# A change to a kernel

A Trainium2 kernel in Tile. Each change is traced through the code before it is run; then its result is given, and at the end why.

## The inputs

From the reference program:

~~~python
D_MODEL = 1024
BATCH = 1
SEQ = 512
DEPTH = 2
HEAD_DIM = 64
ATT_HEADS = 6
CONV_GROUPS = 4
RWKV_HEADS = 6
ATT_W = ATT_HEADS * HEAD_DIM
CONV_W = CONV_GROUPS * HEAD_DIM
RWKV_W = RWKV_HEADS * HEAD_DIM
D_MIX = ATT_W + CONV_W + RWKV_W
DIFF_HALF = HEAD_DIM // 2
CONV_K = 3
DECAY_LORA = 64
ICLR_LORA = 64
GATE_LORA = 128
RWKV_SPLITS = (RWKV_W, RWKV_W, RWKV_W, DECAY_LORA, ICLR_LORA, GATE_LORA)
RWKV_COLS = 3 * RWKV_W + DECAY_LORA + ICLR_LORA + GATE_LORA
N_IN = 3 * ATT_W + 3 * CONV_W + RWKV_COLS
D_FF = 4 * D_MODEL
Q_BLOCK = 128
NORM_EPS = 1e-6
GN_EPS = 64e-5
kernel_name = 'hymba_diffattn_shortconv_rwkv7'
_drawn_inputs = setup_inputs
def setup_inputs(seed: int = 0) -> dict:
    key = jax.random.key(seed)
    ks = iter(jax.random.split(key, 32))
    f32 = jnp.float32
    nrm = lambda shape, scale: jax.random.normal(next(ks), shape, f32) * scale
    uni = lambda shape: jax.random.uniform(next(ks), shape, f32)
    L = DEPTH
    return {
        'x': nrm((BATCH, SEQ, D_MODEL), 1.0),
        'norm_mix_g': 1.0 + nrm((L, D_MODEL), 0.02),
        'w_in': nrm((L, D_MODEL, N_IN), D_MODEL ** -0.5),
        'lam_q1': nrm((L, DIFF_HALF), 0.1),
        'lam_k1': nrm((L, DIFF_HALF), 0.1),
        'lam_q2': nrm((L, DIFF_HALF), 0.1),
        'lam_k2': nrm((L, DIFF_HALF), 0.1),
        'subln_g': 1.0 + nrm((L, HEAD_DIM), 0.02),
        'conv_w': nrm((L, CONV_K, CONV_W), CONV_K ** -0.5),
        'shift_mu': uni((L, RWKV_COLS)),
        'rwkv_w0': -6.0 + 5.0 * uni((L, RWKV_W)),
        'rwkv_w_up': nrm((L, DECAY_LORA, RWKV_W), 0.1 * DECAY_LORA ** -0.5),
        'rwkv_a0': nrm((L, RWKV_W), 0.1),
        'rwkv_a_up': nrm((L, ICLR_LORA, RWKV_W), 0.5 * ICLR_LORA ** -0.5),
        'rwkv_g_up': nrm((L, GATE_LORA, RWKV_W), GATE_LORA ** -0.5),
        'rwkv_k_k': 0.85 + nrm((L, RWKV_W), 0.02),
        'rwkv_k_a': 1.0 + nrm((L, RWKV_W), 0.02),
        'rwkv_r_k': nrm((L, RWKV_HEADS, HEAD_DIM), 0.1),
        'lnx_g': 1.0 + nrm((L, RWKV_W), 0.02),
        'lnx_b': nrm((L, RWKV_W), 0.02),
        'w_out': nrm((L, D_MIX, D_MODEL), D_MIX ** -0.5),
        'norm_mlp_g': 1.0 + nrm((L, D_MODEL), 0.02),
        'w_mlp_up': nrm((L, D_MODEL, D_FF), D_MODEL ** -0.5),
        'w_mlp_down': nrm((L, D_FF, D_MODEL), D_FF ** -0.5),
        'final_norm_g': 1.0 + nrm((D_MODEL,), 0.02),
    }
def setup_inputs(seed=0):
    import zlib
    import numpy as np
    out = dict(_drawn_inputs(seed))
    spreads = {}
    factors = {'lam_q1': 4.0,
     'subln_g': 4.887,
     'rwkv_w_up': 8.0,
     'rwkv_a0': 3.852,
     'rwkv_k_k': 5.642,
     'rwkv_k_a': 6.025,
     'lnx_g': 8.0,
     'lnx_b': 7.828,
     'final_norm_g': 2.87}
    for name, (base, spread) in spreads.items():
        noise = np.random.default_rng([zlib.crc32(name.encode()), seed]).standard_normal(out[name].shape)
        drawn = base * np.exp(spread * noise) if base else spread * noise
        out[name] = __import__('jax').numpy.asarray(drawn.astype(out[name].dtype))
    for name, factor in factors.items():
        out[name] = (out[name] * factor).astype(out[name].dtype)
    return out
~~~

## The kernel

This version passes the check below.

~~~python
import math
from contextlib import ExitStack
import numpy as np
import concourse.bass as bass
import concourse.tile as tile
from concourse import mybir
from concourse._compat import with_exitstack
F32 = mybir.dt.float32
F32R = mybir.dt.float32r
BF16 = mybir.dt.bfloat16
I32 = mybir.dt.int32
AF = mybir.ActivationFunctionType
ALU = mybir.AluOpType
AX = mybir.AxisListType
PSUM = bass.MemoryType.PSUM
L = 2
D = 1024
S = 512
P = 128
NK = D // P
NB = S // P
C = 64
NCH = S // C
HD = 64
ATT_H = 6
EPS = 1e-6
GN_EPS = 64e-5
NG_IN = 26
NG_OUT = 8
NG_UP = 32
NG_DN = 32
K_ORD = (0, 5, 3, 1, 6, 4, 2, 7)
K_EARLY = 6
INV_LAG = 0
ORDER = "R0 A0 C0 R0 R1 A0 R0 A1 C1 R1 R2 A1 R1 A2 O0 O2 R2 A2 O4 O6 R2"
NG = NG_IN + NG_OUT + NG_UP + NG_DN
C_GMIX, C_GMLP, C_SUB, C_CONV, C_MU = 0, 8, 16, 17, 23
C_A0, C_KK, C_KA, C_RK, C_LG, C_LB = 34, 37, 40, 43, 46, 49
N_PRM = 52
K_ID, K_TRI, K_CENT, K_BONE, K_GM, K_LV = 0, 128, 256, 384, 512, 640
K_M16 = K_LV + C
K_CAUS = K_M16 + C
K_BO2 = K_CAUS + 128
N_CST = K_BO2 + 2
def _constants():
    c = np.zeros((P, N_CST), np.float32)
    i = np.arange(P)
    same = (i[:, None] // C) == (i[None, :] // C)
    c[:, K_ID:K_ID + P] = np.eye(P)
    c[:, K_TRI:K_TRI + P] = np.where(same & (i[:, None] <= i[None, :]), -math.exp(-0.5), 0.0)
    c[:, K_CENT:K_CENT + P] = np.eye(P) - np.where(same, 1.0 / HD, 0.0)
    c[:, K_BONE:K_BONE + P] = same
    s = (i % C)[:, None]
    t = np.arange(C)[None, :]
    c[:, K_GM:K_GM + C] = s < t
    c[:, K_GM + C:K_GM + 2 * C] = s <= t
    m = 16
    c[:, K_LV:K_LV + C] = (s // (2 * m) == t // (2 * m)) & ((s // m) % 2 == 0) & ((t // m) % 2 == 1)
    c[:, K_M16:K_M16 + C] = s // m == t // m
    c[:, K_CAUS:K_CAUS + P] = np.where(i[None, :] <= i[:, None], 0.0, -3.0e38)
    c[:, K_BO2] = i < C
    c[:, K_BO2 + 1] = i >= C
    return c
@with_exitstack
def tile_trunk(ctx: ExitStack, tc: tile.TileContext, xT, wts, prm_d, cst_d, lora_d, gup_d, lam_d, fin_d, out):
    nc = tc.nc
    act, dve, pool, pe = nc.scalar, nc.vector, nc.gpsimd, nc.tensor
    cp = ctx.enter_context(tc.tile_pool(name="cp", bufs=1))
    wp = ctx.enter_context(tc.tile_pool(name="wp", bufs=2))
    ps = ctx.enter_context(tc.tile_pool(name="ps", bufs=2, space=PSUM))
    dp = ctx.enter_context(tc.tile_pool(name="dp", bufs=2, space=bass.MemoryType.DRAM))
    def psum(tag, bufs, name):
        return ps.tile([P, 512], F32, tag=tag, bufs=bufs, name=name)
    x = [cp.tile([P, S], F32, tag=f"x{j}", name=f"x{j}") for j in range(NK)]
    xv = xT.rearrange("(j p) s -> j p s", p=P)
    for j in range(NK):
        nc.sync.dma_start(x[j], xv[j])
    prm = [cp.tile([P, N_PRM], F32, tag=f"prm{l}", name=f"prm{l}") for l in range(L)]
    for l in range(L):
        nc.scalar.dma_start(prm[l], prm_d[l])
    cst = cp.tile([P, N_CST], F32, tag="cst", name="cst")
    nc.scalar.dma_start(cst, cst_d)
    fin = cp.tile([P, NK], F32, tag="fin", name="fin")
    nc.scalar.dma_start(fin, fin_d)
    lamr = cp.tile([P, L, 2, 2, 32], F32, tag="lamr", name="lamr")
    nc.scalar.dma_start(lamr.rearrange("p a b c d -> p (a b c d)"),
                        lam_d.unsqueeze(0).to_broadcast([P, L * 128]))
    ident = cst[:, K_ID:K_ID + P]
    tri = cst[:, K_TRI:K_TRI + P]
    cent = cst[:, K_CENT:K_CENT + P]
    bone = cst[:, K_BONE:K_BONE + P]
    gmask = cst[:, K_GM:K_GM + P]
    bo2 = cst[:, K_BO2:K_BO2 + 2]
    ones1 = cp.tile([P, 1], F32, tag="ones1", name="ones1")
    dve.memset(ones1, 1.0)
    idb = cp.tile([P, P], BF16, tag="idb", name="idb")
    dve.tensor_copy(idb, ident)
    causb = cp.tile([P, P], BF16, tag="causb", name="causb")
    dve.tensor_copy(causb, cst[:, K_CAUS:K_CAUS + P])
    drv = []
    for l in range(L):
        d = cp.tile([P, 16], F32, tag=f"drv{l}", name=f"drv{l}")
        dve.tensor_scalar(d[:, 0:11], prm[l][:, C_MU:C_MU + 11], -1.0, 1.0, ALU.mult, ALU.add)
        dve.tensor_scalar(d[:, 11:14], prm[l][:, C_KA:C_KA + 3], -1.0, 1.0, ALU.mult, ALU.add)
        li = 0.8 - 0.6 * math.exp(-0.3 * l)
        dve.tensor_scalar(d[:, 14:15], prm[l][:, C_SUB:C_SUB + 1], 1.0 - li, None, ALU.mult)
        drv.append(d)
    lpr = cp.tile([P, L, 2, 32], F32, tag="lpr", name="lpr")
    dve.tensor_tensor(lpr, lamr[:, :, :, 0, :], lamr[:, :, :, 1, :], ALU.mult)
    lsum = cp.tile([P, L, 2], F32, tag="lsum", name="lsum")
    dve.tensor_reduce(lsum, lpr, AX.X, ALU.add)
    lexp = cp.tile([P, L, 2], F32, tag="lexp", name="lexp")
    nlam = cp.tile([P, L], F32, tag="nlam", name="nlam")
    def lam_exp():
        act.activation(lexp.rearrange("p a b -> p (a b)"), lsum.rearrange("p a b -> p (a b)"), AF.Exp)
        for l in range(L):
            li = 0.8 - 0.6 * math.exp(-0.3 * l)
            dve.tensor_tensor(nlam[:, l:l + 1], lexp[:, l, 1:2], lexp[:, l, 0:1], ALU.subtract)
            dve.tensor_scalar(nlam[:, l:l + 1], nlam[:, l:l + 1], 1.0, -li, ALU.mult, ALU.add)
    WB = 3
    def weights(g, k0=0, k1=NK):
        for a in range(k0, k1, 4):
            n = min(4, k1 - a)
            raw = wp.tile([P, 4, P], F32, tag="raw", bufs=WB, name=f"raw{g}_{a}")
            nc.sync.dma_start(raw[:, :n].rearrange("p k c -> p (k c)"), wts[g, :, a * P:(a + n) * P])
            hi = wp.tile([P, 4, P], F32R, tag="whi", bufs=WB, name=f"whi{g}_{a}")
            lo = wp.tile([P, 4, P], F32R, tag="wlo", bufs=WB, name=f"wlo{g}_{a}")
            act.copy(hi[:, :n], raw[:, :n])
            dve.tensor_tensor(lo[:, :n], raw[:, :n], hi[:, :n].bitcast(F32), ALU.subtract)
            for k in range(n):
                yield hi[:, k], lo[:, k]
    last_mm = []
    def mm3(out_ps, w, acts):
        n = len(acts)
        for k, ((whi, wlo), (ahi, alo)) in enumerate(zip(w, acts)):
            pe.matmul(out_ps, whi, ahi, start=(k == 0), stop=False)
            pe.matmul(out_ps, whi, alo, start=False, stop=False)
            ins = pe.matmul(out_ps, wlo, ahi, start=False, stop=(k == n - 1))
            last_mm.append(ins.ins)
    def rsqrt(y, xin, n, mul, add, mx=None):
        xx = cp.tile([P, 24], F32, tag="rsx", bufs=2, name="rsx")[:, :n]
        t = cp.tile([P, 24], F32, tag="rst", bufs=2, name="rst")[:, :n]
        if mx is None:
            dve.tensor_scalar(xx, xin, mul, add, ALU.mult, ALU.add)
        else:
            dve.tensor_scalar(xx, xin, mx, None, ALU.max)
        dve.tensor_scalar(t.bitcast(I32), xx.bitcast(I32), 1, None, ALU.logical_shift_right)
        dve.tensor_scalar(y.bitcast(I32), t.bitcast(I32), -1, 0x5F3759DF, ALU.mult, ALU.add)
        for _ in range(3):
            dve.tensor_tensor(t, y, y, ALU.mult)
            dve.scalar_tensor_tensor(t, t, -0.5, xx, ALU.mult, ALU.mult)
            dve.scalar_tensor_tensor(y, t, 1.5, y, ALU.add, ALU.mult)
    def act_split(hi, lo, src):
        act.copy(hi, src)
        dve.tensor_tensor(lo, src, hi.bitcast(F32), ALU.subtract)
    nrm = {}
    def norm_tile(j, key):
        sq = wp.tile([P, S], F32, tag="sq", bufs=2, name=f"sq{key}_{j}")
        act.activation(sq, x[j], AF.Square)
        if j == 0:
            acc = wp.tile([P, S], F32, tag="acc", bufs=1, name=f"acc{key}")
            nrm[key] = acc
            pool.tensor_copy(acc, sq)
        else:
            pool.tensor_tensor(nrm[key], nrm[key], sq, ALU.add)
    def norm_stat(key, square=False):
        acc = nrm[key]
        pt = psum("rp", 2, f"pss{key}")
        for b in range(NB):
            pe.matmul(pt[:, b:b + 1], acc[:, b * P:(b + 1) * P], ones1, start=True, stop=True)
        r = cp.tile([P, NB], F32, tag="rr", bufs=2, name=f"rr{key}")
        rsqrt(r, pt[:, :NB], NB, 1.0 / D, EPS)
        if square:
            dve.tensor_tensor(r, r, r, ALU.mult)
        rb = psum("rp", 2, f"prb{key}")
        for b in range(NB):
            pe.matmul(rb[:, b * P:(b + 1) * P], r[:, b:b + 1].to_broadcast([P, P]), ident, start=True, stop=True)
        rs = cp.tile([P, S], F32, tag="rs", bufs=1, name=f"rs{key}")
        act.copy(rs, rb)
        return rs
    def scaled(j, gcol, key):
        hi = cp.tile([P, S], F32R, tag=f"ahi{j}", name=f"ahi{key}_{j}")
        lo = cp.tile([P, S], F32R, tag=f"alo{j}", name=f"alo{key}_{j}")
        act.activation(hi, x[j], AF.Identity, scale=gcol)
        dve.scalar_tensor_tensor(lo, x[j], gcol, hi.bitcast(F32), ALU.mult, ALU.subtract)
        return hi, lo
    def head_stat(prod, key, tag, bufs):
        pt = psum(tag, bufs, f"phs{key}")
        for b in range(NB):
            pe.matmul(pt[:, 2 * b:2 * b + 2], prod[:, b * P:(b + 1) * P], bo2, start=True, stop=True)
        return pt[:, :2 * NB]
    def head_bcast(r, key, tag, bufs):
        rb = psum(tag, bufs, f"phb{key}")
        rw = cp.tile([P, 2 * NB, HD], F32, tag="rw", bufs=2, name=f"rw{key}")
        act.copy(rw, r.unsqueeze(2).to_broadcast([P, 2 * NB, HD]))
        for b in range(NB):
            pe.transpose(rb[:, b * P:(b + 1) * P], rw[:, 2 * b:2 * b + 2].rearrange("p h f -> p (h f)"), ident)
        return rb
    for j in range(NK):
        norm_tile(j, "m0")
    acts = [scaled(j, prm[0][:, C_GMIX + j:C_GMIX + j + 1], "m0") for j in range(NK)]
    for l in range(L):
        pr = prm[l]
        dr = drv[l]
        wbase = l * NG
        key = f"m{l}"
        with ExitStack() as mx:
            mp = mx.enter_context(tc.tile_pool(name=f"mp{l}", bufs=1))
            lor = mp.tile([P, 2, 384], F32, tag="pT", bufs=1, name=f"lor{l}")
            nc.scalar.dma_start(lor, lora_d[l])
            gup = mp.tile([P, 384], F32, tag="gup", name=f"gup{l}")
            nc.scalar.dma_start(gup, gup_d[l])
            rs = None
            def proj(g, name):
                nonlocal rs
                pt = psum("mm", 2, f"pj{l}_{g}")
                mm3(pt, weights(wbase + g), acts)
                if rs is None:
                    rs = norm_stat(key)
                return pt
            def tmp(name, tag="tp", bufs=6):
                return mp.tile([P, S], F32, tag=tag, bufs=bufs, name=f"{name}_{l}")
            def shifted(g, n, out, name):
                pt = proj(g, name)
                p = mp.tile([P, S + 1], F32, tag="pe1", bufs=2, name=f"p{name}_{l}")
                dve.memset(p[:, 0:1], 0.0)
                dve.tensor_tensor(p[:, 1:], pt, rs, ALU.mult)
                d = tmp(f"d{name}")
                act.activation(d, p[:, 1:], AF.Identity, scale=dr[:, n:n + 1])
                dve.scalar_tensor_tensor(out, p[:, :S], pr[:, C_MU + n:C_MU + n + 1], d, ALU.mult, ALU.add)
                return out
            zwa = shifted(24, 9, tmp("zwa"), "wa")
            th = tmp("th")
            act.activation(th[:C], zwa[:C], AF.Tanh)
            dve.memset(th[C:C + 1], 1.0)
            sg = mp.tile([P, NB, 384], F32, tag="sg", name=f"sg{l}")
            for b in range(NB):
                pw = psum("rp", 2, f"pw{l}_{b}")
                pe.matmul(pw[:, :384], th[:C + 1, b * P:(b + 1) * P], lor[:C + 1, 0], start=True, stop=True)
                act.activation(sg[:, b], pw[:, :384], AF.Sigmoid)
            av = []
            for t in range(3):
                pa = psum("rp", 2, f"pa{l}_{t}")
                pe.matmul(pa, lor[C:, 1, t * P:(t + 1) * P], zwa[C:], start=True, stop=True)
                a = mp.tile([P, S], F32, tag="av", bufs=3, name=f"av{l}_{t}")
                act.activation(a, pa, AF.Sigmoid, bias=pr[:, C_A0 + t:C_A0 + t + 1])
                av.append(a)
            zg = shifted(25, 10, tmp("zg"), "g")
            sgd = mp.tile([P, S], F32, tag="sgd", name=f"sgd{l}")
            act.activation(sgd, zg, AF.Sigmoid)
            if l == 0:
                lam_exp()
            mixed = [None] * NK
            def mix_out(j, src):
                hi = cp.tile([P, S], F32R, tag=f"ahi{j}", name=f"mhi{l}_{j}")
                lo = cp.tile([P, S], F32R, tag=f"alo{j}", name=f"mlo{l}_{j}")
                act_split(hi, lo, src)
                mixed[j] = (hi, lo)
            def rwkv_pair(t):
                n = f"{l}_{t}"
                zk = shifted(18 + t, 3 + t, tmp(f"zk{t}"), f"k{t}")
                zr = shifted(15 + t, 0 + t, tmp(f"zr{t}"), f"r{t}")
                zvp = mp.tile([P, C + S], F32, tag="zv", bufs=1, name=f"zv{n}")
                dve.memset(zvp[:, :C], 0.0)
                zv = shifted(21 + t, 6 + t, zvp[:, C:], f"v{t}")
                a = av[t]
                dx = mp.tile([P, NCH, C + 1], F32, tag="dx", name=f"dx{n}")
                di = tmp(f"di{t}")
                pl = psum("rp", 2, f"pl{n}")
                for b in range(NB):
                    pe.matmul(pl[:, b * P:(b + 1) * P], sg[:, b, t * P:(t + 1) * P], tri, start=True, stop=True)
                dve.memset(dx[:, :, 0:1], 1.0)
                act.activation(dx[:, :, 1:], pl.rearrange("p (c s) -> p c s", s=C), AF.Exp)
                act.activation(di, pl, AF.Exp, scale=-1.0)
                dc = mp.tile([P, NCH], F32, tag="dc", bufs=2, name=f"dc{n}")
                pool.tensor_copy(dc, dx[:, :, C])
                sq = tmp(f"ksq{t}")
                kcol = pr[:, C_KK + t:C_KK + t + 1]
                act.activation(sq, zk, AF.Square, scale=kcol)
                st = head_stat(sq, f"k{n}", "rp", 2)
                rk = cp.tile([P, 2 * NB], F32, tag="rk", bufs=2, name=f"rk{n}")
                rsqrt(rk, st, 2 * NB, 1.0, 0.0, mx=1e-24)
                rb = head_bcast(rk, f"k{n}", "rp", 2)
                kkn = tmp(f"kkn{t}")
                dve.scalar_tensor_tensor(kkn, zk, kcol, rb, ALU.mult, ALU.mult)
                t1 = tmp(f"t1{t}")
                act.activation(t1, a, AF.Identity, scale=pr[:, C_KA + t:C_KA + t + 1], bias=dr[:, 11 + t:12 + t])
                k2 = tmp(f"k2{t}")
                pool.tensor_tensor(k2, zk, t1, ALU.mult)
                bb = tmp(f"bb{t}")
                pool.tensor_tensor(bb, kkn, a, ALU.mult)
                pd = tmp(f"pd{t}")
                dve.scalar_tensor_tensor(pd, zr, pr[:, C_RK + t:C_RK + t + 1], k2, ALU.mult, ALU.mult)
                pb = psum("rp", 2, f"pb{n}")
                pe.matmul(pb, bone, pd, start=True, stop=True)
                bon = mp.tile([P, S], F32, tag="bon", bufs=2, name=f"bon{n}")
                dve.tensor_tensor(bon, pb, zv, ALU.mult)
                c3 = lambda ap: ap.rearrange("p (c s) -> p c s", s=C)
                wk = mp.tile([P, NCH, 2, 3, C], F32, tag="wk", bufs=2, name=f"wk{n}")
                bk = mp.tile([P, NCH, 2, C], F32, tag="bk", bufs=1, name=f"bk{n}")
                for h in range(2):
                    r = slice(h * C, (h + 1) * C)
                    dve.scalar_tensor_tensor(wk[r, :, h, 0], c3(kkn)[r], -1.0, dx[r, :, :C], ALU.mult, ALU.mult)
                    pool.tensor_tensor(wk[r, :, h, 2], c3(zr)[r], dx[r, :, 1:], ALU.mult)
                    pool.tensor_tensor(bk[r, :, h], c3(bb)[r], c3(di)[r], ALU.mult)
                    dve.tensor_tensor(bk[r, :, 1 - h], c3(k2)[r], c3(di)[r], ALU.mult)
                vs = mp.tile([P, NCH, 2, HD], F32, tag="vs", bufs=2, name=f"vs{n}")
                pv = psum("rp", 2, f"pv{n}")
                pv2 = psum("rp", 2, f"pw2{n}")
                for b in range(NB):
                    pe.transpose(pv[:, b * P:(b + 1) * P], zvp[:, C + b * P:C + (b + 1) * P], ident)
                    pe.transpose(pv2[:, b * P:(b + 1) * P], zvp[:, b * P:(b + 1) * P], ident)
                q4 = lambda ap: ap.rearrange("p (b h v) -> p b h v", h=2, v=HD)
                dve.tensor_copy(vs[:C, 0::2, 1], q4(pv)[:C, :, 1])
                act.copy(vs[C:, 1::2, 0], q4(pv)[C:, :, 0])
                act.copy(vs[C:, 0::2, 0], q4(pv2)[C:, :, 0])
                dve.tensor_copy(vs[:C, 1:7:2, 1], q4(pv2)[:C, 1:4, 1])
                pv3 = psum("rp", 2, f"pw3{n}")
                pe.transpose(pv3[:C, :P], zvp[:, C + 7 * C:], ident)
                act.copy(vs[:C, 7, 1], pv3[:C, HD:P])
                kb = mp.tile([P, NCH, P], F32, tag="kb", bufs=2, name=f"kb{n}")
                for q in range(2):
                    pk = psum("rp", 2, f"pk{n}_{q}")
                    for i in range(4):
                        pe.transpose(pk[:, i * P:(i + 1) * P],
                                     bk[:, 4 * q + i].rearrange("p a s -> p (a s)"), ident)
                    act.copy(kb[:, 4 * q:4 * q + 4], pk.rearrange("p (c f) -> p c f", f=P))
                nn = mp.tile([P, NCH, C], F32, tag="nn", bufs=1, name=f"nn{n}")
                for q in range(2):
                    for h in range(2):
                        r = slice(h * C, (h + 1) * C)
                        o = slice((1 - h) * C, (2 - h) * C)
                        cs = slice(4 * q, 4 * q + 4)
                        pg = psum("rp", 2, f"pg{n}_{q}_{h}")
                        for i in range(4):
                            c = 4 * q + i
                            pe.matmul(pg[:, i * P:(i + 1) * P], bk[r, c].rearrange("p a s -> p (a s)"),
                                      wk[r, c, h, 0::2], start=True, stop=True)
                        g4 = pg.rearrange("p (c a s) -> p c a s", a=2, s=C)
                        act.copy(nn[r, cs], g4[r, :, 0])
                        dve.tensor_tensor(wk[o, cs, h, 0], g4[o, :, 0],
                                          gmask[o, :C].unsqueeze(1).to_broadcast([C, 4, C]), ALU.mult)
                        dve.tensor_tensor(wk[:, cs, h, 1], g4[:, :, 1],
                                          gmask[:, C:].unsqueeze(1).to_broadcast([P, 4, C]), ALU.mult)
                B = 16
                m16 = cst[:, K_M16:K_M16 + C]
                nm = mp.tile([P, NCH, C], F32, tag="ee", bufs=1, name=f"nm{n}")
                pool.tensor_tensor(nm, nn, m16.unsqueeze(1).to_broadcast([P, NCH, C]), ALU.mult)
                nd = mp.tile([P, NCH, B], F32, tag="nd", bufs=1, name=f"nd{n}")
                dve.tensor_reduce(nd, nm.rearrange("p c (i s) -> p c s i", s=B), AX.X, ALU.add)
                dn = dp.tile([NCH, P, B], F32, tag="dn", bufs=2, name=f"dn{n}")
                nc.sync.dma_start(dn.rearrange("c p s -> p c s"), nd)
                nb = mp.tile([C, B, B], F32, tag="nb", bufs=1, name=f"nb{n}")
                nc.sync.dma_start(nb, dn.rearrange("c (i r) s -> (c i) r s", r=B))
                xb = mp.tile([C, B, B], F32, tag="xb", bufs=1, name=f"xb{n}")
                pool.memset(xb, 0.0)
                pool.memset(xb.rearrange("p r s -> p (r s)")[:, 0::B + 1], 1.0)
                for k in range(B - 1, 0, -1):
                    m = B - k
                    tt = mp.tile([C, B * B // 4], F32, tag="tt", bufs=1, name=f"tt{n}_{k}")
                    t3 = tt[:, :k * m].rearrange("p (r s) -> p r s", s=m)
                    pool.tensor_tensor(t3, nb[:, :k, k:k + 1].to_broadcast([C, k, m]),
                                       xb[:, k:k + 1, k:].to_broadcast([C, k, m]), ALU.mult)
                    pool.tensor_tensor(xb[:, :k, k:], xb[:, :k, k:], t3, ALU.add)
                dm = dp.tile([NCH, P, B], F32, tag="dm", bufs=2, name=f"dm{n}")
                nc.sync.dma_start(dm.rearrange("c (i r) s -> (c i) r s", r=B), xb)
                xd = mp.tile([P, NCH, B], F32, tag="xd", bufs=1, name=f"xd{n}")
                nc.sync.dma_start(xd, dm.rearrange("c p s -> p c s"))
                yield
                x16 = mp.tile([P, NCH, C], F32, tag="x16", bufs=1, name=f"x16_{n}")
                dve.tensor_tensor(x16.rearrange("p c (i s) -> p c i s", s=B),
                                  xd.unsqueeze(2).to_broadcast([P, NCH, C // B, B]),
                                  m16.rearrange("p (i s) -> p i s", s=B).unsqueeze(1).to_broadcast([P, NCH, C // B, B]),
                                  ALU.mult)
                flat = lambda ap: ap.rearrange("p c s -> p (c s)")
                lv = cst[:, K_LV:K_LV + C].unsqueeze(1).to_broadcast([P, NCH, C])
                ee = mp.tile([P, NCH, C], F32, tag="ee", bufs=1, name=f"ee{n}")
                pool.tensor_tensor(ee, nn, lv, ALU.mult)
                yi = mp.tile([P, NCH, C], F32, tag="yi", bufs=1, name=f"yi{n}")
                dve.transpose(flat(yi), flat(x16))
                px = psum("rp", 2, f"px{n}")
                with tc.issue_after(last_mm[-1 - INV_LAG]):
                    for c in range(NCH):
                        for h in range(2):
                            r = slice(h * C, (h + 1) * C)
                            pe.matmul(px[r, c * C:(c + 1) * C], ee[r, c], yi[r, c], start=True, stop=True)
                rt = mp.tile([P, NCH, C], F32, tag="rt", bufs=1, name=f"rt{n}")
                act.copy(rt, c3(px))
                px2 = psum("rp", 2, f"py{n}")
                for c in range(NCH):
                    for h in range(2):
                        r = slice(h * C, (h + 1) * C)
                        pe.matmul(px2[r, c * C:(c + 1) * C], rt[r, c], x16[r, c], start=True, stop=True)
                xi = x16
                dve.tensor_tensor(xi, c3(px2), x16, ALU.add)
                yj = mp.tile([P, NCH, C], F32, tag="yi", bufs=1, name=f"yj{n}")
                dve.transpose(flat(yj), flat(xi))
                px = psum("rp", 2, f"pz{n}")
                H = C // 2
                for c in range(NCH):
                    for h in range(2):
                        u0, u1 = slice(h * C, h * C + H), slice(h * C + H, (h + 1) * C)
                        pe.matmul(px[u1, c * H:(c + 1) * H], nn[u0, c, H:], yj[u0, c, :H], start=True, stop=True)
                rt2 = mp.tile([P, NCH, H], F32, tag="rt", bufs=1, name=f"rt2{n}")
                for h in range(2):
                    u1 = slice(h * C + H, (h + 1) * C)
                    act.copy(rt2[u1], px[u1, :NCH * H].rearrange("p (c s) -> p c s", s=H))
                px2 = psum("rp", 2, f"pzz{n}")
                for c in range(NCH):
                    for h in range(2):
                        u0, u1 = slice(h * C, h * C + H), slice(h * C + H, (h + 1) * C)
                        pe.matmul(px2[u0, c * H:(c + 1) * H], rt2[u1, c], xi[u1, c, H:], start=True, stop=True)
                for h in range(2):
                    u0 = slice(h * C, h * C + H)
                    act.copy(xi[u0, :, H:], px2[u0, :NCH * H].rearrange("p (c s) -> p c s", s=H))
                yield
                py = psum("yy", 1, f"pyy{n}")
                RO = [(slice(0, C), slice(C, P)), (slice(C, P), slice(0, C))]
                for c in range(NCH):
                    pu = psum("rc", 1, f"pu{n}_{c}")
                    for h, (r, o) in enumerate(RO):
                        q = slice(0, P) if c else o
                        pe.matmul(pu[r, 0:C], wk[q, c, h, 0], vs[q, c, h], start=True, stop=True)
                    u = mp.tile([P, HD], F32, tag="u", bufs=2, name=f"u{n}_{c}")
                    dve.tensor_copy(u, pu[:, 0:C])
                    dcol = dc[:, c:c + 1]
                    if 0 < c < NCH - 1:
                        sd = mp.tile([P, HD], F32, tag="sd", bufs=2, name=f"sd{n}_{c}")
                    if c:
                        for h, (r, o) in enumerate(RO):
                            pe.matmul(py[r, c * C:(c + 1) * C], vs[r, c, h], wk[r, c, h, 2], start=True, stop=False)
                            if c < NCH - 1:
                                if h == 0:
                                    dve.tensor_scalar(sd[r], vs[r, c, h], dcol[r], None, ALU.mult)
                                else:
                                    act.activation(sd[r], vs[r, c, h], AF.Identity, scale=dcol[r])
                    for h, (r, o) in enumerate(RO):
                        pe.matmul(pu[r, C:2 * C], xi[r, c], u[r], start=True, stop=True)
                    dve.tensor_copy(vs[:C, c, 0], pu[:C, C:2 * C])
                    act.copy(vs[C:, c, 1], pu[C:, C:2 * C])
                    if c < NCH - 1:
                        for h, (r, o) in enumerate(RO):
                            pe.matmul(pu[r, 2 * C:3 * C], kb[:, c, r], vs[:, c, h], start=True, stop=True)
                        for h, (r, o) in enumerate(RO):
                            if c == 0:
                                dve.tensor_scalar(vs[r, c + 1, h], pu[r, 2 * C:3 * C], dcol[r], None, ALU.mult)
                            else:
                                dve.scalar_tensor_tensor(vs[r, c + 1, h], pu[r, 2 * C:3 * C], dcol[r], sd[r],
                                                         ALU.mult, ALU.add)
                    for h, (r, o) in enumerate(RO):
                        pe.matmul(py[r, c * C:(c + 1) * C], vs[:, c, h], wk[:, c, h, 1], start=(c == 0), stop=True)
                y = tmp(f"y{t}", "ty", 2)
                act.copy(y, py)
                pc = psum("rc", 1, f"pc{n}")
                pe.matmul(pc, cent, y, start=True, stop=True)
                ysq = tmp(f"ysq{t}", "ty", 2)
                act.activation(ysq, pc, AF.Square)
                yc = tmp(f"yc{t}", "mix", 4)
                act.activation(yc, pc, AF.Identity, scale=pr[:, C_LG + t:C_LG + t + 1])
                st = head_stat(ysq, f"y{n}", "rc", 1)
                ry = cp.tile([P, 2 * NB], F32, tag="ry", bufs=2, name=f"ry{n}")
                rsqrt(ry, st, 2 * NB, 1.0 / HD, GN_EPS)
                rb = head_bcast(ry, f"y{n}", "rc", 1)
                dve.tensor_tensor(yc, yc, rb, ALU.mult)
                dve.scalar_tensor_tensor(yc, yc, pr[:, C_LB + t:C_LB + t + 1], bon, ALU.add, ALU.add)
                pgt = psum("rc", 1, f"pgt{n}")
                pe.matmul(pgt, gup[:, t * P:(t + 1) * P], sgd, start=True, stop=True)
                dve.tensor_tensor(yc, yc, pgt, ALU.mult)
                mix_out(5 + t, yc)
            def conv(i):
                pc_ = proj(11 + i, f"c{i}")
                cc = tmp(f"cc{i}", "tc", 2)
                dve.tensor_tensor(cc, pc_, rs, ALU.mult)
                pu_ = proj(13 + i, f"u{i}")
                uu = tmp(f"uu{i}", "tc", 2)
                dve.tensor_tensor(uu, pu_, rs, ALU.mult)
                z = mp.tile([P, S + 2], F32, tag="cz", bufs=1, name=f"cz{l}_{i}")
                dve.memset(z[:, 0:2], 0.0)
                pool.tensor_tensor(z[:, 2:], cc, uu, ALU.mult)
                pb_ = proj(9 + i, f"b{i}")
                bg = tmp(f"bg{i}", "tc", 2)
                dve.tensor_tensor(bg, pb_, rs, ALU.mult)
                tap = lambda j: pr[:, C_CONV + 2 * j + i:C_CONV + 2 * j + i + 1]
                y0 = tmp(f"cy{i}", "mix", 4)
                act.activation(y0, z[:, 0:S], AF.Identity, scale=tap(0))
                dve.scalar_tensor_tensor(y0, z[:, 1:S + 1], tap(1), y0, ALU.mult, ALU.add)
                dve.scalar_tensor_tensor(y0, z[:, 2:S + 2], tap(2), y0, ALU.mult, ALU.add)
                pool.tensor_tensor(y0, y0, bg, ALU.mult)
                mix_out(3 + i, y0)
            def att_pair(t):
                n = f"{l}_{t}"
                pq = proj(t, f"q{t}")
                q = mp.tile([P, S], F32, tag="q", bufs=1, name=f"q{n}")
                dve.scalar_tensor_tensor(q, pq, 32 ** -0.5, rs, ALU.mult, ALU.mult)
                pk = proj(3 + t, f"kk{t}")
                k = mp.tile([P, S], F32, tag="k", bufs=1, name=f"k{n}")
                dve.tensor_tensor(k, pk, rs, ALU.mult)
                pv = proj(6 + t, f"vv{t}")
                vf = tmp(f"vf{t}", "ta", 2)
                dve.tensor_tensor(vf, pv, rs, ALU.mult)
                v = mp.tile([P, NB, P], F32, tag="v", bufs=1, name=f"v{n}")
                pt = psum("at", 2, f"pvt{n}")
                for b in range(NB):
                    pe.transpose(pt[:, b * P:(b + 1) * P], vf[:, b * P:(b + 1) * P], ident)
                act.copy(v, pt.rearrange("p (b f) -> p b f", f=P))
                yield
                osq = tmp(f"osq{t}", "ta", 2)
                os_ = tmp(f"os{t}", "ta", 2)
                koff = (0, 4, 7, 9)
                for h in range(2):
                    pT = mp.tile([P, 10, P], F32, tag="pT", bufs=1, name=f"pT{n}_{h}")
                    for b in range(NB):
                        nk = (b + 1) * P
                        pp = []
                        sm = mp.tile([P, 4], F32, tag="sm4", bufs=4, name=f"sm{n}_{h}_{b}")
                        for e in range(2):
                            r = slice(h * C + e * 32, h * C + e * 32 + 32)
                            sc = psum("at", 2, f"sc{n}_{h}_{b}_{e}")
                            pe.matmul(sc[:, :nk], q[r, b * P:(b + 1) * P], k[r, :nk], start=True, stop=False)
                            pe.matmul(sc[:, b * P:nk], idb, causb, start=False, stop=True)
                            mxx = mp.tile([P, 1], F32, tag="mx", bufs=4, name=f"mx{n}_{h}_{b}_{e}")
                            dve.tensor_reduce(mxx, sc[:, :nk], AX.X, ALU.max, negate=True)
                            p_ = mp.tile([P, S], F32, tag="pp", bufs=3, name=f"pp{n}_{h}_{b}_{e}")
                            act.activation(p_[:, :nk], sc[:, :nk], AF.Exp, bias=mxx, accum_out=sm[:, e:e + 1])
                            pp.append(p_)
                        dve.reciprocal(sm[:, 2:4], sm[:, 0:2])
                        dve.tensor_tensor(sm[:, 3:4], sm[:, 3:4], nlam[:, l:l + 1], ALU.mult)
                        dve.tensor_scalar(pp[0][:, :nk], pp[0][:, :nk], sm[:, 2:3], None, ALU.mult)
                        dve.scalar_tensor_tensor(pp[0][:, :nk], pp[1][:, :nk], sm[:, 3:4], pp[0][:, :nk],
                                                 ALU.mult, ALU.add)
                        ptt = psum("at", 2, f"ptt{n}_{h}_{b}")
                        for kk in range(b + 1):
                            pe.transpose(ptt[:, kk * P:(kk + 1) * P], pp[0][:, kk * P:(kk + 1) * P], ident)
                        for kk in range(b + 1):
                            act.copy(pT[:, koff[kk] + b - kk], ptt[:, kk * P:(kk + 1) * P])
                    po = psum("at", 2, f"po{n}_{h}")
                    r = slice(h * C, (h + 1) * C)
                    for kk in range(NB):
                        pe.matmul(po[r, kk * P:], v[:, kk, r],
                                  pT[:, koff[kk]:koff[kk] + NB - kk].rearrange("p b q -> p (b q)"),
                                  start=(kk == 0), stop=(kk == NB - 1))
                    act.activation(osq[r], po[r], AF.Square)
                    act.activation(os_[r], po[r], AF.Identity, scale=dr[r, 14:15])
                st = head_stat(osq, f"o{n}", "at", 2)
                ro = cp.tile([P, 2 * NB], F32, tag="ro", bufs=2, name=f"ro{n}")
                rsqrt(ro, st, 2 * NB, 1.0 / HD, EPS)
                rb = head_bcast(ro, f"o{n}", "at", 2)
                om = tmp(f"om{t}", "mix", 4)
                dve.tensor_tensor(om, os_, rb, ALU.mult)
                mix_out(t, om)
            def out_proj(k0, k1, js):
                for j in js:
                    pt = psum("mm", 2, f"po{l}_{j}_{k0}")
                    mm3(pt, weights(wbase + NG_IN + j, k0, k1), [mixed[k] for k in K_ORD[k0:k1]])
                    dve.tensor_tensor(x[j], pt, x[j], ALU.add)
                    if k1 == NK:
                        norm_tile(j, f"f{l}")
            rw, at = [rwkv_pair(t) for t in range(3)], [att_pair(t) for t in range(3)]
            for step in ORDER.split():
                n = int(step[1:])
                if step[0] == "R":
                    next(rw[n], None)
                elif step[0] == "A":
                    next(at[n], None)
                elif step[0] == "C":
                    conv(n)
                elif step[0] == "O":
                    out_proj(0, K_EARLY, range(n, n + 2))
            out_proj(K_EARLY, NK, range(NK))
        key = f"f{l}"
        acts = [scaled(j, pr[:, C_GMLP + j:C_GMLP + j + 1], key) for j in range(NK)]
        with ExitStack() as mx:
            fp = mx.enter_context(tc.tile_pool(name=f"fp{l}", bufs=1))
            RING = 10
            mids = {}
            rs2 = None
            def up(i):
                pt = psum("mm", 2, f"up{l}_{i}")
                mm3(pt, weights(wbase + NG_IN + NG_OUT + i), acts)
                r = fp.tile([P, S], F32, tag="r", bufs=2, name=f"r{l}_{i}")
                act.activation(r, pt, AF.Relu)
                m = fp.tile([P, S], F32, tag="m", bufs=2, name=f"m{l}_{i}")
                dve.tensor_tensor(m, pt, r, ALU.mult)
                hi = fp.tile([P, S], F32R, tag="mh", bufs=RING, name=f"mh{l}_{i}")
                lo = fp.tile([P, S], F32R, tag="ml", bufs=RING, name=f"ml{l}_{i}")
                act.copy(hi, m)
                pool.tensor_tensor(lo, m, hi.bitcast(F32), ALU.subtract)
                mids[i] = (hi, lo)
            done = 0
            for g in range(4):
                while done < min(32, 8 * g + RING):
                    up(done)
                    done += 1
                    if rs2 is None:
                        rs2 = norm_stat(key, square=True)
                for j in range(NK):
                    pt = psum("mm", 2, f"dn{l}_{g}_{j}")
                    mm3(pt, weights(wbase + NG_IN + NG_OUT + NG_UP + 8 * g + j), [mids[8 * g + k] for k in range(8)])
                    dd = fp.tile([P, S], F32, tag="dd", bufs=3, name=f"dd{l}_{g}_{j}")
                    dve.tensor_tensor(dd, pt, rs2, ALU.mult)
                    (dve if g == 3 else pool).tensor_tensor(x[j], x[j], dd, ALU.add)
                    if g == 3:
                        norm_tile(j, f"m{l + 1}")
        if l + 1 < L:
            acts = [scaled(j, prm[l + 1][:, C_GMIX + j:C_GMIX + j + 1], f"m{l + 1}") for j in range(NK)]
    rs = norm_stat(f"m{L}")
    ov = out.rearrange("(j p) s -> j p s", p=P)
    for j in range(NK):
        o = wp.tile([P, S], F32, tag="sq", bufs=2, name=f"ob{j}")
        dve.scalar_tensor_tensor(o, x[j], fin[:, j:j + 1], rs, ALU.mult, ALU.mult)
        nc.sync.dma_start(ov[j], o)
def _cols(v):
    return np.ascontiguousarray(v.reshape(-1, P).T)
def _layout(inputs):
    a = {k: np.asarray(v) for k, v in inputs.items()}
    xT = np.ascontiguousarray(a["x"].reshape(S, D).T)
    def groups(w):
        k, n = w.shape
        return w.reshape(k // P, P, n // P, P).transpose(2, 1, 0, 3)
    w = np.empty((L * NG, P, NK, P), np.float32)
    for l in range(L):
        b = l * NG
        w[b:b + NG_IN] = groups(a["w_in"][l])
        b += NG_IN
        w[b:b + NG_OUT] = groups(a["w_out"][l])[:, :, K_ORD]
        b += NG_OUT
        w[b:b + NG_UP] = groups(a["w_mlp_up"][l])
        b += NG_UP
        for g in range(4):
            w[b + 8 * g:b + 8 * g + 8] = groups(a["w_mlp_down"][l][g * D:(g + 1) * D])
    prm = np.zeros((L, P, N_PRM), np.float32)
    lora = np.zeros((L, P, 2, 384), np.float32)
    for l in range(L):
        prm[l, :, C_GMIX:C_GMIX + 8] = _cols(a["norm_mix_g"][l])
        prm[l, :, C_GMLP:C_GMLP + 8] = _cols(a["norm_mlp_g"][l])
        prm[l, :, C_SUB] = np.tile(a["subln_g"][l], 2)
        for j in range(3):
            prm[l, :, C_CONV + 2 * j:C_CONV + 2 * j + 2] = _cols(a["conv_w"][l, j])
        prm[l, :, C_MU:C_MU + 11] = _cols(a["shift_mu"][l])
        for c, name in ((C_A0, "rwkv_a0"), (C_KK, "rwkv_k_k"), (C_KA, "rwkv_k_a"), (C_LG, "lnx_g"), (C_LB, "lnx_b")):
            prm[l, :, c:c + 3] = _cols(a[name][l])
        prm[l, :, C_RK:C_RK + 3] = _cols(a["rwkv_r_k"][l].reshape(-1))
        lora[l, :64, 0] = a["rwkv_w_up"][l]
        lora[l, 64, 0] = a["rwkv_w0"][l]
        lora[l, 64:, 1] = a["rwkv_a_up"][l]
    lam = np.stack([np.stack([np.stack([a["lam_q1"][l], a["lam_k1"][l]]),
                              np.stack([a["lam_q2"][l], a["lam_k2"][l]])]) for l in range(L)]).reshape(-1)
    return {
        "xT": xT,
        "wts": w.reshape(L * NG, P, NK * P),
        "prm": prm,
        "cst": _constants(),
        "lora": lora,
        "gup": np.ascontiguousarray(a["rwkv_g_up"]),
        "lam": np.ascontiguousarray(lam),
        "fin": _cols(a["final_norm_g"]),
    }
def kernel(**inputs):
    import concourse.bacc as _bacc
    from concourse.bass_utils import run_bass_kernel_spmd as _run
    arrays = _layout(inputs)
    nc = _bacc.Bacc("TRN2", target_bir_lowering=False, num_devices=1, dynamic_dma_scratch_size=1024)
    args = [nc.dram_tensor(n, a.shape, mybir.dt.from_np(a.dtype), kind="ExternalInput").ap() for n, a in arrays.items()]
    args.append(nc.dram_tensor("outT", (D, S), F32, kind="ExternalOutput").ap())
    with tile.TileContext(nc) as tc:
        tile_trunk(tc, *args)
    r = _run(nc, [arrays], core_ids=[0])
    got = r.results[0]["outT"]
    return np.ascontiguousarray(got.T).reshape(1, S, D)
~~~

## The check

Each version is built for the chip and then run in the instruction-level simulator with its race detector on. The run must end, and the outputs must be finite and agree with the reference within bounds. A version can fail by a data race, a semaphore race, a deadlock, NaN or inf, wrong values, a read of memory that it has not written, or a refusal by the build. The simulator fills memory that was never written with NaN and refuses most reads of bytes that still belong to an earlier tile. Tile gives a tile its slot at its first write; tiles of one tag take their slots in the order in which the code first writes them, while other ready work may be reordered; a deadlock over slots is found when the kernel is built.

## Change 1, to the kernel above

~~~diff
--- before.py
+++ after.py
@@ -32,7 +32,7 @@
 K_ORD = (0, 5, 3, 1, 6, 4, 2, 7)
 K_EARLY = 6
 INV_LAG = 0
-ORDER = "R0 A0 C0 R0 R1 A0 R0 A1 C1 R1 R2 A1 R1 A2 O0 O2 R2 A2 O4 O6 R2"
+ORDER = "R0 A0 C0 R0 R1 A0*8 R0*6 A1 C1 R1 R2 A1*8 R1*6 A2 O0 O1 O2 O3 R2*7 A2*8 O4 O5 O6 O7"
 NG = NG_IN + NG_OUT + NG_UP + NG_DN
 C_GMIX, C_GMLP, C_SUB, C_CONV, C_MU = 0, 8, 16, 17, 23
 C_A0, C_KK, C_KA, C_RK, C_LG, C_LB = 34, 37, 40, 43, 46, 49
@@ -304,27 +304,6 @@
                     pool.tensor_tensor(wk[r, :, h, 2], c3(zr)[r], dx[r, :, 1:], ALU.mult)
                     pool.tensor_tensor(bk[r, :, h], c3(bb)[r], c3(di)[r], ALU.mult)
                     dve.tensor_tensor(bk[r, :, 1 - h], c3(k2)[r], c3(di)[r], ALU.mult)
-                vs = mp.tile([P, NCH, 2, HD], F32, tag="vs", bufs=2, name=f"vs{n}")
-                pv = psum("rp", 2, f"pv{n}")
-                pv2 = psum("rp", 2, f"pw2{n}")
-                for b in range(NB):
-                    pe.transpose(pv[:, b * P:(b + 1) * P], zvp[:, C + b * P:C + (b + 1) * P], ident)
-                    pe.transpose(pv2[:, b * P:(b + 1) * P], zvp[:, b * P:(b + 1) * P], ident)
-                q4 = lambda ap: ap.rearrange("p (b h v) -> p b h v", h=2, v=HD)
-                dve.tensor_copy(vs[:C, 0::2, 1], q4(pv)[:C, :, 1])
-                act.copy(vs[C:, 1::2, 0], q4(pv)[C:, :, 0])
-                act.copy(vs[C:, 0::2, 0], q4(pv2)[C:, :, 0])
-                dve.tensor_copy(vs[:C, 1:7:2, 1], q4(pv2)[:C, 1:4, 1])
-                pv3 = psum("rp", 2, f"pw3{n}")
-                pe.transpose(pv3[:C, :P], zvp[:, C + 7 * C:], ident)
-                act.copy(vs[:C, 7, 1], pv3[:C, HD:P])
-                kb = mp.tile([P, NCH, P], F32, tag="kb", bufs=2, name=f"kb{n}")
-                for q in range(2):
-                    pk = psum("rp", 2, f"pk{n}_{q}")
-                    for i in range(4):
-                        pe.transpose(pk[:, i * P:(i + 1) * P],
-                                     bk[:, 4 * q + i].rearrange("p a s -> p (a s)"), ident)
-                    act.copy(kb[:, 4 * q:4 * q + 4], pk.rearrange("p (c f) -> p c f", f=P))
                 nn = mp.tile([P, NCH, C], F32, tag="nn", bufs=1, name=f"nn{n}")
                 for q in range(2):
                     for h in range(2):
@@ -367,7 +346,7 @@
                 xd = mp.tile([P, NCH, B], F32, tag="xd", bufs=1, name=f"xd{n}")
                 nc.sync.dma_start(xd, dm.rearrange("c p s -> p c s"))
                 yield
-                x16 = mp.tile([P, NCH, C], F32, tag="x16", bufs=1, name=f"x16_{n}")
+                x16 = mp.tile([P, NCH, C], F32, tag="x16", bufs=2, name=f"x16_{n}")
                 dve.tensor_tensor(x16.rearrange("p c (i s) -> p c i s", s=B),
                                   xd.unsqueeze(2).to_broadcast([P, NCH, C // B, B]),
                                   m16.rearrange("p (i s) -> p i s", s=B).unsqueeze(1).to_broadcast([P, NCH, C // B, B]),
@@ -414,6 +393,27 @@
                     u0 = slice(h * C, h * C + H)
                     act.copy(xi[u0, :, H:], px2[u0, :NCH * H].rearrange("p (c s) -> p c s", s=H))
                 yield
+                vs = mp.tile([P, NCH, 2, HD], F32, tag="vs", bufs=1, name=f"vs{n}")
+                pv = psum("rp", 2, f"pv{n}")
+                pv2 = psum("rp", 2, f"pw2{n}")
+                for b in range(NB):
+                    pe.transpose(pv[:, b * P:(b + 1) * P], zvp[:, C + b * P:C + (b + 1) * P], ident)
+                    pe.transpose(pv2[:, b * P:(b + 1) * P], zvp[:, b * P:(b + 1) * P], ident)
+                q4 = lambda ap: ap.rearrange("p (b h v) -> p b h v", h=2, v=HD)
+                dve.tensor_copy(vs[:C, 0::2, 1], q4(pv)[:C, :, 1])
+                act.copy(vs[C:, 1::2, 0], q4(pv)[C:, :, 0])
+                act.copy(vs[C:, 0::2, 0], q4(pv2)[C:, :, 0])
+                dve.tensor_copy(vs[:C, 1:7:2, 1], q4(pv2)[:C, 1:4, 1])
+                pv3 = psum("rp", 2, f"pw3{n}")
+                pe.transpose(pv3[:C, :P], zvp[:, C + 7 * C:], ident)
+                act.copy(vs[:C, 7, 1], pv3[:C, HD:P])
+                kb = mp.tile([P, NCH, P], F32, tag="kb", bufs=1, name=f"kb{n}")
+                for q in range(2):
+                    pk = psum("rp", 2, f"pk{n}_{q}")
+                    for i in range(4):
+                        pe.transpose(pk[:, i * P:(i + 1) * P],
+                                     bk[:, 4 * q + i].rearrange("p a s -> p (a s)"), ident)
+                    act.copy(kb[:, 4 * q:4 * q + 4], pk.rearrange("p (c f) -> p c f", f=P))
                 py = psum("yy", 1, f"pyy{n}")
                 RO = [(slice(0, C), slice(C, P)), (slice(C, P), slice(0, C))]
                 for c in range(NCH):
@@ -449,6 +449,8 @@
                                                          ALU.mult, ALU.add)
                     for h, (r, o) in enumerate(RO):
                         pe.matmul(py[r, c * C:(c + 1) * C], vs[:, c, h], wk[:, c, h, 1], start=(c == 0), stop=True)
+                    if c % 2:
+                        yield
                 y = tmp(f"y{t}", "ty", 2)
                 act.copy(y, py)
                 pc = psum("rc", 1, f"pc{n}")
@@ -520,7 +522,7 @@
                             pe.matmul(sc[:, b * P:nk], idb, causb, start=False, stop=True)
                             mxx = mp.tile([P, 1], F32, tag="mx", bufs=4, name=f"mx{n}_{h}_{b}_{e}")
                             dve.tensor_reduce(mxx, sc[:, :nk], AX.X, ALU.max, negate=True)
-                            p_ = mp.tile([P, S], F32, tag="pp", bufs=3, name=f"pp{n}_{h}_{b}_{e}")
+                            p_ = mp.tile([P, S], F32, tag="pp", bufs=2, name=f"pp{n}_{h}_{b}_{e}")
                             act.activation(p_[:, :nk], sc[:, :nk], AF.Exp, bias=mxx, accum_out=sm[:, e:e + 1])
                             pp.append(p_)
                         dve.reciprocal(sm[:, 2:4], sm[:, 0:2])
@@ -533,6 +535,8 @@
                             pe.transpose(ptt[:, kk * P:(kk + 1) * P], pp[0][:, kk * P:(kk + 1) * P], ident)
                         for kk in range(b + 1):
                             act.copy(pT[:, koff[kk] + b - kk], ptt[:, kk * P:(kk + 1) * P])
+                        if b < NB - 1:
+                            yield
                     po = psum("at", 2, f"po{n}_{h}")
                     r = slice(h * C, (h + 1) * C)
                     for kk in range(NB):
@@ -541,6 +545,8 @@
                                   start=(kk == 0), stop=(kk == NB - 1))
                     act.activation(osq[r], po[r], AF.Square)
                     act.activation(os_[r], po[r], AF.Identity, scale=dr[r, 14:15])
+                    if h == 0:
+                        yield
                 st = head_stat(osq, f"o{n}", "at", 2)
                 ro = cp.tile([P, 2 * NB], F32, tag="ro", bufs=2, name=f"ro{n}")
                 rsqrt(ro, st, 2 * NB, 1.0 / HD, EPS)
@@ -557,15 +563,16 @@
                         norm_tile(j, f"f{l}")
             rw, at = [rwkv_pair(t) for t in range(3)], [att_pair(t) for t in range(3)]
             for step in ORDER.split():
-                n = int(step[1:])
-                if step[0] == "R":
-                    next(rw[n], None)
-                elif step[0] == "A":
-                    next(at[n], None)
-                elif step[0] == "C":
-                    conv(n)
-                elif step[0] == "O":
-                    out_proj(0, K_EARLY, range(n, n + 2))
+                n = int(step[1])
+                for _ in range(int(step[3:] or 1)):
+                    if step[0] == "R":
+                        next(rw[n], None)
+                    elif step[0] == "A":
+                        next(at[n], None)
+                    elif step[0] == "C":
+                        conv(n)
+                    elif step[0] == "O":
+                        out_proj(0, K_EARLY, range(n, n + 1))
             out_proj(K_EARLY, NK, range(NK))
         key = f"f{l}"
         acts = [scaled(j, pr[:, C_GMLP + j:C_GMLP + j + 1], key) for j in range(NK)]
~~~

### Trace

1. The diff, in order.
   - `ORDER`: repeat counts added; the `O` steps become single.
   - `vs`, `pv`, `pv2`, `pv3`, `kb`, `pk`: block removed from before the first `yield` (tags `vs`, `rp`, `kb`; reads `zvp`, `bk`).
   - `x16`: bufs 1 to 2.
   - The same block is put in after the second `yield`, with `vs` and `kb` bufs 2 to 1.
   - A `yield` after each odd `c` of the chunk loop (PSUM tags `rc`, `yy`).
   - `pp`: bufs 3 to 2.
   - A `yield` after `b` = 0, 1, 2 of each head, and one after head 0 (tags `at`, `pT`, `ta`).
   - The dispatch loop parses `step[1]` and `step[3:]`; `out_proj` takes one `j`.

2. Parsing. `"A0*8"` gives n = 0 and `step[3:]` = `"8"`, so 8 trips. `"R0"` gives an empty string, so `or 1` gives 1. `"O7"` gives `range(7, 8)`. The steps O0 to O7 each appear once, so every `x[j]` still gets its first partial sum. The parsing is sound.

3. Do the counts exhaust the generators? `rwkv_pair` yields twice, then at c = 1, 3, 5, 7, so the seventh `next` ends it. R0 gets 1 + 1 + 6 = 8 calls, the eighth returning None. R1 gets 1 + 1 + 6 = 8, and R2 gets 1 + 7 = 8. `att_pair` yields once, then 3 + 1 + 3 = 7 times, so call 9 finishes it. A0, A1 and A2 each get 1 + 8 = 9, which is exactly enough.

4. Is `mixed` filled before O0? `K_ORD[:6]` is 0, 5, 3, 1, 6, 4. Entries 0 and 1 come from A0*8 and A1*8, entries 3 and 4 from C0 and C1, entries 5 and 6 from R0*6 and R1*6. All precede O0. Entries 2 and 7 are written by A2*8 and R2*7, before the final `out_proj(K_EARLY, NK, ...)`. Nothing is missing.

5. Space. `x16` adds 8·64·4 = 2048 bytes per partition. `vs` loses 8·2·64·4 = 4096, `kb` loses 8·128·4 = 4096, and `pp` loses 2048. The net is 8192 bytes less. PSUM tags and their counts do not change.

6. Is `pp` with two slots enough? Each `b` writes `pp[0]` and `pp[1]`, and both are last read before the next `b` writes: `pp[1]` in the `scalar_tensor_tensor`, `pp[0]` in the transposes into `ptt`. The next tile only waits for those. The reuse costs overlap but forms no cycle.

7. The attention yields. Between A0's calls no other step is taken, because `A0*8` runs its eight calls in a row. The one-slot tags `q`, `k`, `v`, `pT` and the two-slot `ta` therefore see pair 1 only after pair 0 ends. The same applies to A1 and A2. The new yields at odd `c` are likewise crossed within one `R0*6`, `R1*6` or `R2*7`, so `pu`, `py` and `sd` are traced in the old order.

8. The moved block now reads `zvp` and `bk` in the third call. What is traced between pair 0's second and third calls? `ORDER` begins `R0 A0 C0 R0 R1 A0*8 R0*6`. The first R0 goes to the `yield` after `xd`. The second R0 goes to the `yield` after `act.copy(xi...)`. Then R1 runs the whole first section of pair 1. Only later does the first call of `R0*6` run `pe.transpose(pv[...], zvp[...])` and `pe.transpose(pk[...], bk[:, 4*q+i]...)` for pair 0.

9. Slots of those sources. `zvp = mp.tile([P, C + S], F32, tag="zv", bufs=1, ...)` and `bk = mp.tile([P, NCH, 2, C], F32, tag="bk", bufs=1, ...)` are both unchanged with one slot. Pair 1's first writes are `dve.memset(zvp[:, :C], 0.0)` and `pool.tensor_tensor(bk[r, :, h], ...)`. The Python names are local to each generator, so the late reads address pair 0's own tiles. Those tiles must stay alive until the moved transposes have run.

10. Does that produce stale data rather than a wait? A tile's release depends on all of its accessors, the late transposes included. Pair 1's `bk` therefore cannot take the slot until pair 0's `pk` transposes are done. No overwritten read follows; what follows is a wait by earlier-traced code on later-traced code.

11. Can the later transposes be scheduled ahead to free the slot? They do not read anything of pair 1, so their inputs allow it. Their outputs, however, are tiles of tag `rp`: `pv`, `pv2`, `pw3`, then `pk{0}_0`, `pk{0}_1`. Tiles of one tag are first written in code order. In R1's section the `rp` tiles are `pl`, `phsk`, `phbk`, `pb`, then four `pg` tiles, all traced before pair 0's `pv`.

12. The chain with pair 1's `pg`. `pe.matmul(pg[...], bk[r, c]..., wk[r, c, h, 0::2], ...)` is the first write of `pg0_1_0_0`. It needs pair 1's `bk`.
    - Pair 1's `bk` needs the single `bk` slot, hence the release of pair 0's `bk`.
    - That release needs the transposes into `pk0_0_0` and `pk0_0_1`.
    - Those need an `rp` slot, given only after `pg0_1_0_0` has had its first write.
    
    The chain returns to its start: a cycle with no timing in it.

13. A second chain closes earlier. Pair 1's `zv` memset waits for pair 0's `pv`, `pv2` and `pw3` transposes. `dve.tensor_tensor(bon, pb, zv, ALU.mult)` needs pair 1's `zv`, so `pb` keeps one of the two `rp` slots until then. Pair 1's `wk` does not depend on `zv`, but its `pg` does depend on `bk`, and `pv` of pair 0 comes behind all four `pg` in tag order. So `zv` is stuck too.

14. Did the passing order avoid this? There the transposes stood in the first section, before pair 0's `pg` and before the first `yield`. All reads of `zvp` and `bk` were traced before R1 started. The second and third sections read only `nn`, `xd`, `wk`, `vs`, `kb`, `dc` and later results. The move alone stretches both one-slot tiles across R1.

15. Remaining tags. `vs` and `kb` with one slot are first written for pair 1 in `R1*6`, after `R0*6` has ended, so they do not cycle. `wk`, `dc` and `bon` have two slots and span at most two pairs: pair 2's first section comes after `R0*6`. `x16` is written for pair 1 after pair 0 ended. `nn` of pair 0 is last read in its second section, before R1. R2's first section repeats the fault of step 12, as it precedes `R1*6`.

16. Weighing. The space, the counts and the data mapping hold. The fault is a slot cycle over `bk` (and `zv`) with the ordered `rp` tag, in layer 0 at R1. It is present on every schedule and is met while the kernel is scheduled at build, before any value is computed. The forecast is a deadlock over slots.

Verdict before the run: it deadlocks (chance of passing: 3 in 100).

### Result

The version deadlocked.

~~~text
DeadlockException: Deadlock detected!
Tile zv0_1_1042 (needed by I-1043, InstMemset from kernel.py::264) is waiting for a slot of tag 'zv' of pool 'mp0' (bufs=1); all of that tag's slots are held by zv0_0_414.
Tile xb0_2_2296 (needed by I-2297, InstMemset from kernel.py::335) is waiting for a slot of tag 'xb' of pool 'mp0' (bufs=1); all of that tag's slots are held by xb0_1_1193.
Tile mhi0_3_866 (needed by I-868, InstTensorCopy from kernel.py::154) is waiting for a slot of tag 'ahi3' of pool 'cp' (bufs=1); all of that tag's slots are held by ahim0_3_149.
Tile pr2_0_2139 (needed by I-2140, InstMemset from kernel.py::226) is waiting for a slot of tag 'pe1' of pool 'mp0' (bufs=2); all of that tag's slots are held by pk2_0_2095, pv1_0_1081.
Tile k21_0_1132 (needed by I-1133, InstTensorTensor from kernel.py::289) is waiting for a slot of tag 'tp' of pool 'mp0' (bufs=6); all of that tag's slots are held by di1_0_1088, dv1_0_1084, kkn1_0_1128, t11_0_1130, zk1_0_954, zr1_0_998.
Tile mhi0_0_1492 (needed by I-1494, InstTensorCopy from kernel.py::154) is waiting for a slot of tag 'ahi0' of pool 'cp' (bufs=1); all of that tag's slots are held by ahim0_0_137.
Tile whi5_4_2883 (needed by I-2885, InstTensorCopy from kernel.py::128) is waiting for a slot of tag 'whi' of pool 'wp' (bufs=3); all of that tag's slots are held by whi2_0_2826, whi2_4_2844, whi5_0_2865.
Tile pj0_2_2823 (needed by I-2830, InstMatmult from kernel.py::136) is waiting for a slot of tag 'mm' of pool 'ps' (bufs=2); all of that tag's slots are held by pj0_17_2102, pj0_23_2147.
Tile raw26_0_2948 (needed by I-2949, InstDMACopy from kernel.py::125) is waiting for a slot of tag 'raw' of pool 'wp' (bufs=3); all of that tag's slots are held by raw5_4_2881, raw8_0_2902, raw8_4_2920.
If the tiles on a line above must be live at the same time, raise bufs= for their tag or give some of them another tag.
  line 672, in kernel: with tile.TileContext(nc) as tc:
~~~

## Trying a fix

Step 13 found the cycle that the message reports: `zv0_1_1042` waits for `zv0_0_414` under `zv` with bufs=1. Step 12 found the same fault over `bk`, which has no line because `k21_0_1132` stalls ahead of it. Both tags need a second slot.

~~~diff
--- before.py
+++ after.py
@@ -261,5 +261,5 @@
                 zk = shifted(18 + t, 3 + t, tmp(f"zk{t}"), f"k{t}")
                 zr = shifted(15 + t, 0 + t, tmp(f"zr{t}"), f"r{t}")
-                zvp = mp.tile([P, C + S], F32, tag="zv", bufs=1, name=f"zv{n}")
+                zvp = mp.tile([P, C + S], F32, tag="zv", bufs=2, name=f"zv{n}")
                 dve.memset(zvp[:, :C], 0.0)
                 zv = shifted(21 + t, 6 + t, zvp[:, C:], f"v{t}")
@@ -298,5 +298,5 @@
                 c3 = lambda ap: ap.rearrange("p (c s) -> p c s", s=C)
                 wk = mp.tile([P, NCH, 2, 3, C], F32, tag="wk", bufs=2, name=f"wk{n}")
-                bk = mp.tile([P, NCH, 2, C], F32, tag="bk", bufs=1, name=f"bk{n}")
+                bk = mp.tile([P, NCH, 2, C], F32, tag="bk", bufs=2, name=f"bk{n}")
                 for h in range(2):
                     r = slice(h * C, (h + 1) * C)
~~~

Pair 1 takes the second slots, so its `pg` tiles can be written before pair 0's late transposes. Pair 2 starts after `R0*6`, so two slots suffice. The added 2304 + 4096 = 6400 bytes fit within the 8192 freed. The remaining risk is a hidden wait among `mix`, `ahi` and `rp`; the projections of A2, which release the `ahi` slots, do not need the moved block, so it seems small. Chance of passing: 91 in 100.

The patched version passed the check.

The run confirms that both patched lines together end the deadlock; no run tested either alone, and the patched version was not run on a chip. The patch cures the fault and keeps every line of the change, spending 6400 of the 8192 freed bytes. Tracing the moved block just before the second `yield` instead would also end its reads before R1, with one slot each.

## Why change 1 failed

A one-slot tile is freed only after its last reader, and the setting states that tiles of one tag are first written in code order. Pair 0's `pv` therefore stands behind pair 1's `pb`, which needs `pd`, hence `k2`. That tile can get its `tp` slot only from dv1_0, whose last reader writes pair 1's `zv`. The message prints no `rp` line; that link follows from the stated order. Before the change, the transposes preceded the first `yield`.

On a chip. The build stops while the instructions are being ordered, so no program exists and nothing reaches a chip.

The trace in hindsight. Steps 8 to 12 decided it, from one-slot `zv` and `bk` stretched across R1 and the `rp` order. Step 12's `bk` circle is sound in the code, but the message shows the stop at `zv` first; step 13 has that pair.

Step 13 is false in "`pb` keeps one of the two `rp` slots": pair 1's `pb` was never written, since its input `pd` needs `k2`, still waiting for a slot. The `tp` link was missed, so the try's "Step 13 found the cycle that the message reports" holds for the `zv` pair alone.

Step 7 is false in "Between A0's calls no other step is taken": C0, R0 and R1 stand between the first A0 and `A0*8`.

Step 14 is false in "read only `nn`, `xd`, `wk`, `vs`, `kb`, `dc` and later results": `bon`, `sgd` and `gup` are read too.

To carry over. When reads of a tile move past a `yield`, list what the step order traces in between. If more tiles of its tag are first written there than the tag has free slots, check whether the moved reads need, through data or through a slot, anything that waits for the new tile.
